# A change to a kernel

A Trainium2 kernel in Tile. Each change is traced through the code before it is run; then its result is given, and at the end why.

## The inputs

From the reference program:

~~~python
D_MODEL = 1024
BATCH = 1
SEQ = 256
DEPTH = 2
N_EVEN = (DEPTH + 1) // 2
N_ODD = DEPTH // 2
HEAD_DIM = 64
CONV_W = 3
A_W = D_MODEL // 2
B_W = D_MODEL - A_W
POOL_WINDOWS = (2, 4, 8, 16)
N_POOL = len(POOL_WINDOWS)
POOL_G = B_W // N_POOL
EV_IN_W = 3 * A_W + B_W
MIX_W = A_W + B_W
H_FOX = D_MODEL // (2 * HEAD_DIM)
H_MOBA = D_MODEL // (2 * HEAD_DIM)
H_ATT = H_FOX + H_MOBA
ATT_W = H_ATT * HEAD_DIM
OD_IN_W = 3 * ATT_W + H_FOX
ATTN_SCALE = HEAD_DIM ** -0.5
FOX_Q_BLOCK = 128
MOBA_BLOCK = 256
MOBA_TOPK = 3
MOBA_Q_CHUNK = 32
T5_BUCKETS = 32
T5_MAX_DIST = 128
FORGET_BIAS_INIT = 2.0
D_FF = 2816
RMS_EPS = 1e-6
kernel_name = "hybrid_conv_pool_fox_moba_trunk"
_drawn_inputs = setup_inputs
def setup_inputs(seed: int = 0) -> dict:
    key = jax.random.key(seed)
    ks = jax.random.split(key, 17)
    f32 = jnp.float32
    def nrm(k, shape, scale):
        return jax.random.normal(k, shape, f32) * scale
    out_scale = (2 * DEPTH) ** -0.5
    return {
        "x": nrm(ks[0], (BATCH, SEQ, D_MODEL), 1.0),
        "mix_norm_g": 1.0 + nrm(ks[1], (DEPTH, D_MODEL), 0.05),
        "ffn_norm_g": 1.0 + nrm(ks[2], (DEPTH, D_MODEL), 0.05),
        "final_norm_g": 1.0 + nrm(ks[3], (D_MODEL,), 0.05),
        "ev_w_in": nrm(ks[4], (N_EVEN, D_MODEL, EV_IN_W), D_MODEL ** -0.5),
        "ev_conv_w": nrm(ks[5], (N_EVEN, CONV_W, A_W), CONV_W ** -0.5),
        "ev_pool_w": nrm(ks[6], (N_EVEN, N_POOL, POOL_G, POOL_G), POOL_G ** -0.5),
        "ev_pool_scale": 1.0 + nrm(ks[7], (N_EVEN, B_W), 0.1),
        "ev_w_out": nrm(ks[8], (N_EVEN, MIX_W, D_MODEL), MIX_W ** -0.5 * out_scale),
        "od_w_in": nrm(ks[9], (N_ODD, D_MODEL, OD_IN_W), D_MODEL ** -0.5),
        "od_b_f": FORGET_BIAS_INIT + nrm(ks[10], (N_ODD, H_FOX), 0.5),
        "od_w_out": nrm(ks[11], (N_ODD, ATT_W, D_MODEL), ATT_W ** -0.5 * out_scale),
        "rel_bias": nrm(ks[12], (T5_BUCKETS, H_MOBA), 0.5),
        "ffn_w_in": nrm(ks[13], (DEPTH, D_MODEL, 2 * D_FF), D_MODEL ** -0.5),
        "ffn_conv_w": nrm(ks[14], (DEPTH, CONV_W, D_FF), CONV_W ** -0.5),
        "ffn_conv_b": nrm(ks[15], (DEPTH, D_FF), 0.02),
        "ffn_w_out": nrm(ks[16], (DEPTH, D_FF, D_MODEL), D_FF ** -0.5 * out_scale),
    }
def setup_inputs(seed=0):
    import zlib
    import numpy as np
    out = dict(_drawn_inputs(seed))
    spreads = {}
    factors = {'od_b_f': 20.175, 'ffn_conv_b': 7.556}
    for name, (base, spread) in spreads.items():
        noise = np.random.default_rng([zlib.crc32(name.encode()), seed]).standard_normal(out[name].shape)
        drawn = base * np.exp(spread * noise) if base else spread * noise
        out[name] = jnp.asarray(drawn.astype(out[name].dtype))
    for name, factor in factors.items():
        out[name] = (out[name] * factor).astype(out[name].dtype)
    return out
~~~

## The kernel

This version passes the check below. Parts that the changes do not touch are left out, as marked.

~~~python
import math
from contextlib import ExitStack
import numpy as np
import concourse.bass as bass
import concourse.tile as tile
from concourse import mybir
from concourse.masks import make_identity
from concourse._compat import with_exitstack
F32 = mybir.dt.float32
F32R = mybir.dt.float32r
AF = mybir.ActivationFunctionType
ALU = mybir.AluOpType
PSUM = bass.MemoryType.PSUM
DRAM = bass.MemoryType.DRAM
P = 128
T = 256
D = 1024
NK = D // P
DFF = 2816
NF = DFF // P
NG = 4
WINDOWS = (2, 4, 8, 16)
PAD = 16
NH = 8
NPAIR = 8
# ... lines 26 to 45 stand in the diff
    psA = pool("psA", 4, space=PSUM)
    psB = pool("psB", 4, space=PSUM)
    order = [4, 5, 6, 7, 0, 1, 2, 3]
    ffn_steps = []
    for f in range(NF):
        ffn_steps.append(("in", f))
        if f >= LAG:
            ffn_steps.append(("out", f - LAG))
    ffn_steps += [("out", f) for f in range(NF - LAG, NF - 2)]
    blocks = []
    def block(key, src, cols, wide):
        blocks.append((key, src, cols, wide))
    def even_out(j):
        block(("eo", j), a["ev_out"][j], D, False)
        block(("eo", j + NG), a["ev_out"][j + NG], D, False)
    for j in range(NG):
        block(("ea", j), a["ev_in"][j, :, 0:2048], 2048, True)
        block(("eb", j), a["ev_in"][j, :, 2048:4096], 2048, True)
        if j == 0:
            block(("pw",), a["ev_pw"], NG * P, False)
        if j >= 2:
            even_out(j - 2)
    even_out(NG - 2)
    even_out(NG - 1)
    def ffn_blocks(l):
        for kind, f in ffn_steps:
            if kind == "in":
                block(("fi", l, f), a["ff_in"][l, f], 2048, True)
            else:
                block(("fo", l, f), a["ff_out"][l, f], D, False)
        for f in (NF - 2, NF - 1):
            block(("fo", l, f), a["ff_out"][l, f], D, False)
    ffn_blocks(0)
    for n in range(2):
        for q in range(2):
            block(("v", n, q), a["od_v"][n, :, q * 2048:(q + 1) * 2048], 2048, True)
        if n == 0:
            block(("wf",), a["od_f"], NK * NH, False)
    for p in order:
        block(("qk", p), a["od_qk"][p], 2048, True)
# ... lines 86 to 120 stand in the diff
    make_identity(nc, ident)
    ones = const.tile([P, 1], F32, name="ones")
    nc.vector.memset(ones, 1.0)
    mhalf = const.tile([P, 2], F32, name="mhalf")
    nc.vector.memset(mhalf, -0.5)
    h = const.tile([P, NK, T], F32, name="h")
    def col(i):
        return vec[:, i:i + 1]
    def new_hg():
        return (hgp.tile([P, NK, T], F32R, tag="hgh", name="hgh"),
                hgp.tile([P, NK, T], F32R, tag="hgl", name="hgl"))
    def scaled_h(hg, b, g0):
        for k in (2 * b, 2 * b + 1):
            scaled_chunk(hg, k, g0)
    def scaled_chunk(hg, k, g0):
        g = col(g0 + k)
        nc.scalar.activation(hg[0][:, k, :], h[:, k, :], AF.Copy, scale=g)
        nc.vector.scalar_tensor_tensor(hg[1][:, k, :], h[:, k, :], g, hg[0].bitcast(F32)[:, k, :],
                                       op0=ALU.mult, op1=ALU.subtract)
# ... lines 140 to 164 stand in the diff
        nc.tensor.matmul(o, wl, xh, start=False, stop=stop, skip_group_check=skip)
    def in_chunk(o, w, base, hg):
        for k in range(NK):
            s = base + k * P
            mm3(o, w[0][:, s:s + P], w[1][:, s:s + P], hg[0][:, k, :], hg[1][:, k, :], k == 0, k == NK - 1)
    def in_pair(z, at, hg):
        for k in range(NK):
# ... lines 172 to 186 stand in the diff
        def __init__(self, ps):
            self.t = [ps.tile([P, 2, T], F32, tag="ps", name=f"acc{b}") for b in range(4)]
            self.first = [True] * NK
        def add(self, dc, w, y, last):
            o = self.t[dc // 2][:, dc % 2, :]
            s = dc * P
            mm3(o, w[0][:, s:s + P], w[1][:, s:s + P], y[0], y[1],
                self.first[dc] and dc % 2 == 0, last, skip=True)
            self.first[dc] = False
        def add_all(self, w, y):
            for dc in range(NK):
                self.add(dc, w, y, False)
    class Stats:
        def __init__(self):
            self.sum = None
        def feed(self, b):
            sq = nrm.tile([P, 2, T], F32, tag="sq", name="sq")
            nc.scalar.activation(sq, h[:, 2 * b:2 * b + 2, :], AF.Square)
            if self.sum is None:
                self.sum = sq
            else:
                s = nrm.tile([P, 2, T], F32, tag="sqs", name="sqs")
                nc.gpsimd.tensor_add(s, self.sum, sq)
                self.sum = s
        def columns(self, ps):
            tot = nrm.tile([P, T], F32, tag="tot", name="tot", bufs=1)
            nc.gpsimd.tensor_add(tot, self.sum[:, 0, :], self.sum[:, 1, :])
            self.p = ps.tile([P, 512], F32, tag="ps", name="pst")
            for i in range(2):
                nc.tensor.matmul(self.p[:, i:i + 1], tot[:, i * P:(i + 1) * P], ones, start=True, stop=True)
            self.rcol = rstd(self.p)
            return self.rcol
        def rows(self):
            for i in range(2):
                nc.tensor.transpose(self.p[:, 256 + i * P:256 + (i + 1) * P],
                                    self.rcol[:, i:i + 1].to_broadcast([P, P]), ident)
            rrow = nrm.tile([P, T], F32, tag="rrow", name="rrow")
            nc.scalar.copy(rrow, self.p[:, 256:512])
            return rrow
    def rstd(p):
        var = nrm.tile([P, 2], F32, tag="var", name="var")
        nc.vector.tensor_scalar(var, p[:, 0:2], 1.0 / D, EPS, op0=ALU.mult, op1=ALU.add)
        rcol = nrm.tile([P, 2], F32, tag="rcol", name="rcol")
        nc.gpsimd.tensor_tensor(rcol, var, mhalf, op=ALU.pow)
        return rcol
    def close(acc, tail, b):
        for dc in (2 * b, 2 * b + 1):
            for i, (w, y) in enumerate(tail):
                acc.add(dc, w, y, i == len(tail) - 1)
        hb = h[:, 2 * b:2 * b + 2, :]
        nc.vector.tensor_add(hb, acc.t[b], hb)
# ... lines 238 to 261 stand in the diff
        nc.gpsimd.memset(lv[:, :, 0:PAD], 0.0)
        ya, yb, pooled = {}, {}, {}
        def at_of(wa, wb, c0):
            def at(k, c):
                w = wa if k < 4 else wb
# ... lines 267 to 281 stand in the diff
                                           op0=ALU.mult, op1=ALU.subtract)
            nc.vector.tensor_mul(pp[:, :w - 1], lv[:, cur, PAD:PAD + w - 1], rc[:, :w - 1])
            nc.vector.tensor_sub(pp[:, :w - 1], pp[:, :w - 1], us[:, :w - 1])
            pooled[j] = split(ev, pp, None, "pp_")
        def pool_map(j):
            zp = psA.tile([P, 2, T], F32, tag="ps", name="zp")
            ph = pooled.pop(j)
# ... lines 289 to 348 stand in the diff
        with tc.tile_pool(name=f"ff{l}", bufs=2) as fp:
            acc = Acc(ps_acc)
            ready = {}
            rrow = None
            z0 = None
            def gate(f, z):
# ... lines 355 to 370 stand in the diff
                if f == 0:
                    def at(k, c):
                        s = c * 1024 + k * P
# ... lines 374 to 390 stand in the diff
            return end(acc, tail)
    rowd = drp.tile([NH, P, 384], F32, name="rowd")
    def t5_rows():
        relb = const.tile([32, NH], F32, name="relb")
        nc.gpsimd.dma_start(relb, a["rel_bias"])
        hot = nrm.tile([P, T], F32, tag="tot", name="hot", bufs=1)
        nc.gpsimd.dma_start(hot[:32, :], a["hot"])
        prow = psA.tile([P, 512], F32, tag="ps", name="prow")
        nc.tensor.matmul(prow[:NH, :T], relb, hot[:32, :], start=True, stop=True)
        row = nrm.tile([P, 2, T], F32, tag="sq", name="row")
        row = row.rearrange("p a b -> p (a b)")[:NH, :384]
        nc.gpsimd.memset(row[:, T:], BIG)
        nc.vector.tensor_copy(row[:, :T], prow[:NH, :T])
        nc.gpsimd.dma_start(rowd, row[:, None, :].to_broadcast([NH, P, 384]))
    st, hg = ffn(0, st, hg, psA, psB, lambda acc, tail: boundary(acc, tail, V_MIX + NK), t5_rows)
    with tc.tile_pool(name="od", bufs=2) as od, tc.tile_pool(name="odc", bufs=1) as odc:
        bf = odc.tile([NH, 1], F32, name="bf")
        nc.gpsimd.dma_start(bf, a["od_b_f"])
        va = [odc.tile([P, D], F32, name=f"va{i}") for i in range(2)]
        def values(n):
            pv = [psA.tile([P, 512], F32, tag="ps", name=f"pv{i}") for i in range(2)]
            for q in range(2):
                w = weights(("v", n, q))
                for kk in range(4):
                    k = q * 4 + kk
                    for i in range(2):
                        xh, xl = (x[:, k, i * P:(i + 1) * P] for x in hg)
                        wh, wl = (x[:, kk * 512:(kk + 1) * 512] for x in w)
                        nc.tensor.matmul(pv[i], xh, wh, start=k == 0, stop=False)
                        nc.tensor.matmul(pv[i], xh, wl, start=False, stop=False)
# ... lines 421 to 427 stand in the diff
        rrow = st.rows()
# ... lines 429 to 439 stand in the diff
        ab = odc.tile([NH, T], F32, name="ab")
# ... lines 441 to 446 stand in the diff
        cur = 0
        for i in range(8):
            s = 1 << i
            nc.gpsimd.tensor_add(fc[:, 1 - cur, P:], fc[:, cur, P:], fc[:, cur, P - s:P + T - s])
            cur = 1 - cur
        fd = drp.tile([NH, T], F32, name="fd")
        nc.gpsimd.dma_start(fd, fc[:, cur, P:])
        values(1)
        fq = odc.tile([P, 2 * NH], F32, name="fq")
        def f_columns():
            pq = psA.tile([P, 512], F32, tag="ps", name="pq")
            for i in range(2):
                nc.tensor.transpose(pq[:, i * NH:(i + 1) * NH], fc[:, cur, P + i * P:P + (i + 1) * P],
                                    ident[:NH, :NH])
            nc.vector.tensor_copy(fq, pq[:, :2 * NH])
        def pair_bias(p):
            b = od.tile([P, 2, T], F32, tag="bias", name="bias", bufs=3)
            if p < 4:
                s = fd[:, :]
                src = bass.AP(tensor=s.tensor, offset=s.offset + 2 * p * T, ap=[[0, P], [T, 2], [1, T]])
            else:
                s = rowd[:, :, :]
                src = bass.AP(tensor=s.tensor, offset=s.offset + 127 + (2 * p - NH) * P * 384,
                              ap=[[383, P], [P * 384, 2], [1, T]])
            nc.sync.dma_start(b, src)
            return b
        def fox_bias(hh, fbh):
            nb = od.tile([P, 384], F32, tag="nb", name="nb")
            nc.gpsimd.tensor_scalar(nb[:, :T], fbh, fq[:, NH + hh:NH + hh + 1], None, op0=ALU.subtract)
            nc.gpsimd.tensor_scalar(nb[:, T:], fbh[:, :P], fq[:, hh:hh + 1], None, op0=ALU.subtract)
            nc.gpsimd.affine_select(nb[:, P:].rearrange("p (a b) -> p a b", a=2),
                                    nb[:, P:].rearrange("p (a b) -> p a b", a=2),
                                    pattern=[[0, 2], [-1, P]], compare_op=ALU.is_ge, fill=BIG, base=0,
                                    channel_multiplier=1)
            return nb[:, :T], nb[:, T:]
        def bias_of(p):
            b = pair_bias(p)
            if p < 4:
                return [fox_bias(2 * p + s, b[:, s, :]) for s in range(2)]
# ... lines 486 to 491 stand in the diff
                kh = qk[s * HD:(s + 1) * HD, 1, :]
                ps = psB.tile([P, 512], F32, tag="ps", name="ps_s")
                nc.tensor.matmul(ps[:, :T], qh[:, P:], kh, start=True, stop=True)
                nc.tensor.matmul(ps[:, T:384], qh[:, :P], kh[:, :P], start=True, stop=True)
                lg = od.tile([P, 384], F32, tag="lg", name="lg")
                mx = od.tile([P, 2], F32, tag="mx", name="mx")
                nc.vector.tensor_tensor_reduce(lg[:, :T], ps[:, :T], n1, 1.0, 3e38, op0=ALU.add, op1=ALU.min,
                                               accum_out=mx[:, 0:1])
                nc.vector.tensor_tensor_reduce(lg[:, T:], ps[:, T:384], n0, 1.0, 3e38, op0=ALU.add, op1=ALU.min,
                                               accum_out=mx[:, 1:2])
                sm = od.tile([P, 2], F32, tag="sm", name="sm")
# ... lines 503 to 513 stand in the diff
            for pr in pr2:
                pt = psB.tile([P, 512], F32, tag="ps", name="ps_t")
                nc.tensor.transpose(pt[:, 0:P], pr[:, T:], ident)
                nc.tensor.transpose(pt[:, P:2 * P], pr[:, 0:P], ident)
                nc.tensor.transpose(pt[:, 2 * P:3 * P], pr[:, P:2 * P], ident)
                ptb = od.tile([P, 384], F32, tag="ptb", name="ptb")
                nc.scalar.copy(ptb, pt[:, :384])
                out2.append(ptb)
            return out2
        def mix(p, ptbs):
            po = psB.tile([P, 512], F32, tag="ps", name="po")
            for s, ptb in enumerate(ptbs):
                hh = 2 * p + s
# ... lines 527 to 533 stand in the diff
            if i == 3:
                f_columns()
            bias = bias_of(p)
            w = weights(("qk", p))
# ... lines 538 to 543 stand in the diff
            if prev is not None:
                ptbs = turn(prev[1])
# ... lines 546 to 557 stand in the diff
        odd_add(2)
        mix(prev[0], ptbs)
        for i in range(3, NPAIR - 2):
            odd_add(i)
        tail = [(weights(("oo", p)), ready[p]) for p in order[-2:]]
        st, hg = boundary(acc, tail, V_FFN + NK)
    def final(acc, tail):
        with tc.tile_pool(name="fin", bufs=1) as fin:
            pt = [psB.tile([P, 512], F32, tag="ps", name=f"fin{n}") for n in range(4)]
            pc = None
            def norm(b):
                nonlocal pc
                sq = nrm.tile([P, 2, T], F32, tag="sq", name="sq")
                nc.scalar.activation(sq, h[:, 2 * b:2 * b + 2, :], AF.Square)
                if pc is None:
                    pc = psA.tile([P, 512], F32, tag="ps", name="pc")
                for c in range(2):
                    k = 2 * b + c
                    for i in range(2):
                        nc.tensor.matmul(pc[:, i:i + 1], sq[:, c, i * P:(i + 1) * P], ones,
                                         start=k == 0 and i == 0, stop=k == NK - 1, skip_group_check=True)
                for c in range(2):
                    k = 2 * b + c
                    hk = fin.tile([P, T], F32, name=f"hk{k}")
                    nc.scalar.activation(hk, h[:, k, :], AF.Copy, scale=col(V_FIN + k))
                    for i in range(2):
                        at = (k % 4) * P
                        nc.tensor.transpose(pt[2 * i + k // 4][:, at:at + P], hk[:, i * P:(i + 1) * P], ident)
            for b in range(4):
                close(acc, tail, b)
                if b >= 1:
                    norm(b - 1)
            norm(3)
            rcol = rstd(pc)
            o = fin.tile([P, 2, D], F32, name="o")
            for n in range(4):
                i, s = n // 2, (n % 2) * 512
                r = rcol[:, i:i + 1]
                if n % 2 == 0:
                    nc.scalar.activation(o[:, i, s:s + 512], pt[n], AF.Copy, scale=r)
                else:
                    nc.vector.tensor_scalar(o[:, i, s:s + 512], pt[n], r, None, op0=ALU.mult)
                (nc.sync if n % 2 == 0 else nc.scalar).dma_start(out[i, :, s:s + 512], o[:, i, s:s + 512])
    ffn(1, st, hg, psB, psA, final)
def _t5_bucket():
    dist = np.arange(T)
    exact = 16
    d = np.maximum(dist, 1).astype(np.float32)
    lg = exact + (np.log(d / np.float32(exact)) / np.float32(math.log(128 / exact)) * np.float32(16)).astype(np.int32)
    return np.where(dist < exact, dist, np.minimum(lg, 31))
def _layout(i):
    def chunks(w):
        k, f = w.shape
        return w.reshape(k // P, P, f // P, P).transpose(2, 1, 0, 3).reshape(f // P, P, k)
    def cols(v):
        return v.reshape(-1, P).T
    a = {}
    a["xt"] = i["x"][0].T.reshape(NK, P, T).transpose(1, 0, 2)
    fcw = i["ffn_conv_w"].reshape(2, 3, NF, P).transpose(3, 0, 2, 1).reshape(P, -1)
    ecw = i["ev_conv_w"][0].reshape(3, NG, P).transpose(2, 1, 0).reshape(P, -1)
    a["vec"] = np.concatenate([cols(i["mix_norm_g"]), cols(i["ffn_norm_g"]), cols(i["final_norm_g"]), ecw,
                               cols(i["ev_pool_scale"][0]), fcw, cols(i["ffn_conv_b"])], axis=1)
    e = chunks(i["ev_w_in"][0])
    e = np.stack([e[12:16], e[4:8], e[8:12], e[0:4]]).reshape(4, NG, P, NK, P)
    a["ev_in"] = e.transpose(1, 2, 3, 0, 4).reshape(NG, P, 4 * D)
    a["ev_pw"] = i["ev_pool_w"][0].transpose(1, 0, 2).reshape(P, NG * P)
    a["ev_out"] = i["ev_w_out"][0].reshape(NK, P, D)
    ff = []
    for l in range(2):
        c = chunks(i["ffn_w_in"][l])
        ff.append(np.concatenate([c[:NF], c[NF:]], axis=2))
    a["ff_in"] = np.stack(ff)
    a["ff_out"] = i["ffn_w_out"].reshape(2, NF, P, D)
    w = i["od_w_in"][0]
    c = chunks(w[:, :2 * D])
    a["od_qk"] = np.concatenate([c[:NK], c[NK:]], axis=2)
    a["od_v"] = w[:, 2 * D:3 * D].reshape(NK, P, 2, 512).transpose(2, 1, 0, 3).reshape(2, P, NK * 512)
    a["od_f"] = w[:, 3 * D:].reshape(NK, P, NH).transpose(1, 0, 2).reshape(P, NK * NH)
    a["od_out"] = i["od_w_out"][0].reshape(NK, P, D)
    a["od_b_f"] = i["od_b_f"].reshape(NH, 1)
# ... lines 638 to 641 left out
    a["rcnt"] = np.broadcast_to((1.0 / np.arange(1, PAD + 1)).astype(np.float32), (P, PAD))
    return a
def kernel(**inputs):
# ... lines 645 to 653 left out
    out = nc.dram_tensor("out", (2, P, D), F32, kind="ExternalOutput").ap()
# ... lines 655 to 657 left out
    return np.asarray(r.results[0]["out"]).reshape(1, T, D)
~~~

## The check

Each version is built for the chip and then run in the instruction-level simulator with its race detector on. The run must end, and the outputs must be finite and agree with the reference within bounds. A version can fail by a data race, a semaphore race, a deadlock, NaN or inf, wrong values, a read of memory that it has not written, or a refusal by the build. The simulator fills memory that was never written with NaN and refuses most reads of bytes that still belong to an earlier tile. Tile gives a tile its slot at its first write; tiles of one tag take their slots in the order in which the code first writes them, while other ready work may be reordered; a deadlock over slots is found when the kernel is built.

## Change 1, to the kernel above

~~~diff
--- before.py
+++ after.py
@@ -26,20 +26,23 @@
 HD = 64
 EPS = 1e-6
 BIG = 1e30
-LOOK = 4
 LAG = 3
-SPLIT = 2048
-PRIO = 100
+WARM = 4
+WIDE = 3
+NARROW = 5
+STAGED = 2
+PIECE = 1024
 V_MIX, V_FFN, V_FIN, V_EC, V_PS, V_FC, V_FB = 0, 16, 32, 40, 52, 56, 188
 V_N = 232
 @with_exitstack
 def trunk(ctx, tc, a, out):
     nc = tc.nc
     pool = lambda name, bufs, **k: ctx.enter_context(tc.tile_pool(name=name, bufs=bufs, **k))
+    ctx.enter_context(tc.manual_schedule())
     const = pool("const", 1)
     stg = pool("stg", 2)
-    wip = pool("wip", 3)
-    wop = pool("wop", 5)
+    wip = pool("wip", WIDE)
+    wop = pool("wop", NARROW)
     hgp = pool("hgp", 1)
     nrm = pool("nrm", 2)
     drp = pool("drp", 1, space=DRAM)
@@ -86,35 +89,69 @@
     for p in order:
         block(("oo", p), a["od_out"][p], D, False)
     ffn_blocks(1)
-    done = {}
-    place = {b[0]: i for i, b in enumerate(blocks)}
-    state = {"next": 0, "used": -1}
-    def block_tiles(i):
-        size = 2048 if blocks[i][3] else D
-        pw = wip if blocks[i][3] else wop
-        st = stg.tile([P, size], F32, tag=f"st{size}", name=f"st{i}")
-        hi = pw.tile([P, size], F32R, tag=f"hi{size}", name=f"hi{i}")
-        lo = pw.tile([P, size], F32R, tag=f"lo{size}", name=f"lo{i}")
-        return st, hi, lo
+    done, staged, live = {}, {}, {True: 0, False: 0}
+    held = []
+    state = {"load": 0, "block": 0, "at": 0}
+    def load():
+        while state["load"] < min(state["block"] + STAGED, len(blocks)):
+            i = state["load"]
+            _, src, cols, wide = blocks[i]
+            size = 2048 if wide else D
+            st = stg.tile([P, size], F32, tag=f"st{size}", name=f"st{i}")
+            nc.sync.dma_start(st[:, :cols], src)
+            staged[i] = st
+            state["load"] += 1
+    def room(wide):
+        return live[wide] < (WIDE if wide else NARROW)
+    def parts(i):
+        wide = blocks[i][3]
+        size = 2048 if wide else D
+        pw = wip if wide else wop
+        live[wide] += 1
+        return (pw.tile([P, size], F32R, tag=f"hi{size}", name=f"hi{i}"),
+                pw.tile([P, size], F32R, tag=f"lo{size}", name=f"lo{i}"))
     def cut(st, hi, lo, s, e):
         nc.scalar.copy(hi[:, s:e], st[:, s:e])
         nc.vector.tensor_sub(lo[:, s:e], st[:, s:e], hi.bitcast(F32)[:, s:e])
-    def emit_block(i):
-        key, src, cols, _ = blocks[i]
-        st, hi, lo = block_tiles(i)
-        nc.sync.dma_start(st[:, :cols], src)
-        step = min(cols, SPLIT)
-        for s in range(0, cols, step):
-            cut(st, hi, lo, s, s + step)
-        done[key] = (hi, lo)
-    def ahead(n=LOOK):
-        while state["next"] < min(state["used"] + 1 + n, len(blocks)):
-            emit_block(state["next"])
-            state["next"] += 1
+    def piece():
+        i = state["block"]
+        if i == len(blocks):
+            return False
+        key, _, cols, wide = blocks[i]
+        if state["at"] == 0:
+            if not room(wide):
+                return False
+            done[key] = parts(i)
+        load()
+        s = state["at"]
+        e = min(cols, s + PIECE)
+        cut(staged[i], *done[key], s, e)
+        state["at"] = e
+        if e == cols:
+            del staged[i]
+            state["block"] += 1
+            state["at"] = 0
+            load()
+        return True
+    def tick(n=1):
+        while n > 0 and piece():
+            n -= 1
     def weights(key):
-        state["used"] = max(state["used"], place[key])
-        ahead(0)
+        while state["block"] <= place[key]:
+            assert piece(), key
+        held.append((key, blocks[place[key]][3]))
         return done.pop(key)
+    def free(keep=()):
+        for key, wide in held:
+            if key not in keep:
+                live[wide] -= 1
+        held[:] = [x for x in held if x[0] in keep]
+    place = {b[0]: i for i, b in enumerate(blocks)}
+    dummy = const.tile([P, T], F32, name="dummy")
+    nc.vector.memset(dummy, 0.0)
+    pw_ = psA.tile([P, 512], F32, tag="ps", name="pwarm")
+    for _ in range(WARM):
+        nc.tensor.matmul(pw_[:, :T], dummy[:, :P], dummy, start=True, stop=True)
     vec = const.tile([P, V_N], F32, name="vec")
     nc.gpsimd.dma_start(vec[:, :NK], a["vec"][:, :NK])
     ident = const.tile([P, P], F32, name="ident")
@@ -140,25 +177,29 @@
     hg = new_hg()
     warm = const.tile([P, 1], F32, name="warm")
     nc.scalar.activation(warm, ones, AF.Square)
-    first = [block_tiles(0), block_tiles(1)]
+    for i in range(2):
+        staged[i] = stg.tile([P, 2048], F32, tag="st2048", name=f"st{i}")
+        done[blocks[i][0]] = parts(i)
+    rc = const.tile([P, PAD], F32, name="rc")
+    cuts = []
     for k in range(NK):
         if k < 2:
             nc.sync.dma_start(h[:, k, :], a["xt"][:, k, :])
         elif k % 2 == 0:
             nc.sync.dma_start(h[:, k:k + 2, :], a["xt"][:, k:k + 2, :])
-        st, hi, lo = first[k // 4]
+        i, at = k // 4, (k % 4) * 512
+        for s, e in ((at, at + 256), (at + 256, at + 512)) if k == 0 else ((at, at + 512),):
+            nc.sync.dma_start(staged[i][:, s:e], blocks[i][1][:, s:e])
+            cuts.append((k, staged[i], *done[blocks[i][0]], s, e))
+    nc.sync.dma_start(vec[:, NK:], a["vec"][:, NK:])
+    nc.sync.dma_start(rc, a["rcnt"])
+    state["load"] = state["block"] = 2
+    load()
+    for k in range(NK):
         scaled_chunk(hg, k, V_MIX)
-        at = (k % 4) * 512
-        for s, e in ((at, at + 256), (at + 256, at + 512)) if k == 0 else ((at, at + 512),):
-            nc.sync.dma_start(st[:, s:e], blocks[k // 4][1][:, s:e])
-            cut(st, hi, lo, s, e)
-    for i in range(2):
-        done[blocks[i][0]] = first[i][1:]
-    nc.sync.dma_start(vec[:, NK:], a["vec"][:, NK:])
-    rc = const.tile([P, PAD], F32, name="rc")
-    nc.sync.dma_start(rc, a["rcnt"])
-    state["next"] = 2
-    ahead(2)
+        for c in cuts:
+            if c[0] == k:
+                cut(*c[1:])
     def mm3(o, wh, wl, xh, xl, start, stop, skip=False):
         nc.tensor.matmul(o, wh, xh, start=start, stop=False, skip_group_check=skip)
         nc.tensor.matmul(o, wh, xl, start=False, stop=False, skip_group_check=skip)
@@ -172,15 +213,19 @@
             for c in range(2):
                 wh, wl = at(k, c)
                 mm3(z[:, c, :], wh, wl, hg[0][:, k, :], hg[1][:, k, :], k == 0 and c == 0, k == NK - 1, skip=True)
-    def split(pool_, src, scale, name, bufs=None):
+    def split(pool_, src, scale, name, bufs=None, between=None):
         kw = {} if bufs is None else {"bufs": bufs}
         hi = pool_.tile([P, T], F32R, tag=name + "h", name=name + "h", **kw)
         lo = pool_.tile([P, T], F32R, tag=name + "l", name=name + "l", **kw)
         if scale is None:
             nc.scalar.copy(hi, src)
+        else:
+            nc.scalar.activation(hi, src, AF.Copy, scale=scale)
+        if between is not None:
+            between()
+        if scale is None:
             nc.vector.tensor_sub(lo, src, hi.bitcast(F32))
         else:
-            nc.scalar.activation(hi, src, AF.Copy, scale=scale)
             nc.vector.scalar_tensor_tensor(lo, src, scale, hi.bitcast(F32), op0=ALU.mult, op1=ALU.subtract)
         return hi, lo
     class Acc:
@@ -238,24 +283,25 @@
     def boundary(acc, tail, g0):
         st = Stats()
         hg = new_hg()
-        with tc.high_priority(offset=PRIO):
-            for b in range(4):
-                close(acc, tail, b)
-                scaled_h(hg, b, g0)
-            for b in range(4):
-                st.feed(b)
-        ahead()
+        for b in range(4):
+            close(acc, tail, b)
+            scaled_h(hg, b, g0)
+            st.feed(b)
+        free()
+        tick(99)
         return st, hg
-    def conv3(t, u, w0, bias=None):
+    def conv_a(t, u, w0, bias=None):
         if bias is None:
             nc.scalar.activation(t, u, AF.Copy, scale=col(w0 + 2))
         else:
             nc.scalar.activation(t, u, AF.Identity, scale=col(w0 + 2), bias=bias)
+    def conv_b(t, u, w0):
         nc.vector.scalar_tensor_tensor(t[:, 1:], u[:, :T - 1], col(w0 + 1), t[:, 1:], op0=ALU.mult, op1=ALU.add)
         nc.vector.scalar_tensor_tensor(t[:, 2:], u[:, :T - 2], col(w0), t[:, 2:], op0=ALU.mult, op1=ALU.add)
     st = Stats()
     for b in range(4):
         st.feed(b)
+        tick()
     with tc.tile_pool(name="ev", bufs=2) as ev, tc.tile_pool(name="evc", bufs=1) as evc:
         n_lv = sum(i + 2 for i in range(NG))
         lv = evc.tile([P, n_lv, PAD + T], F32, name="lv")
@@ -267,15 +313,15 @@
                 s = (k % 4) * 512 + (c0 + c) * P
                 return w[0][:, s:s + P], w[1][:, s:s + P]
             return at
-        def pool_half(j, z):
-            lv_at = sum(i + 2 for i in range(j))
-            us = lv[:, lv_at, PAD:]
-            nc.vector.tensor_mul(us, z, rrow)
-            cur = lv_at
+        def pool_sums(j, z):
+            at = sum(i + 2 for i in range(j))
+            nc.vector.tensor_mul(lv[:, at, PAD:], z, rrow)
             for i in range(j + 1):
                 s = 1 << i
-                nc.gpsimd.tensor_add(lv[:, cur + 1, PAD:], lv[:, cur, PAD:], lv[:, cur, PAD - s:PAD + T - s])
-                cur += 1
+                nc.gpsimd.tensor_add(lv[:, at + i + 1, PAD:], lv[:, at + i, PAD:], lv[:, at + i, PAD - s:PAD + T - s])
+        def pool_less(j):
+            at = sum(i + 2 for i in range(j))
+            us, cur = lv[:, at, PAD:], at + j + 1
             w = WINDOWS[j]
             pp = ev.tile([P, T], F32, tag="pp", name="pp")
             nc.vector.scalar_tensor_tensor(pp[:, w - 1:], lv[:, cur, PAD + w - 1:], 1.0 / w, us[:, w - 1:],
@@ -289,60 +335,71 @@
             mm3(zp[:, 0, :], pwb[0][:, j * P:(j + 1) * P], pwb[1][:, j * P:(j + 1) * P], ph[0], ph[1], True, True)
             yb[j] = split(ev, zp[:, 0, :], col(V_PS + j), "yb", bufs=4)
         def conv_half(j, zx, zy):
-            cs = ev.tile([P, T], F32, tag="cs", name="cs")
-            nc.vector.tensor_mul(cs, zx[:, 1, :], rrow2)
             cv = ev.tile([P, T], F32, tag="cv", name="cv")
-            nc.vector.tensor_mul(cv, zy[:, 0, :], cs)
+            nc.vector.tensor_mul(cv, zx[:, 1, :], rrow2)
+            nc.vector.tensor_mul(cv, zy[:, 0, :], cv)
+            t = ev.tile([P, T], F32, tag="t", name="t")
+            conv_a(t, cv, V_EC + 3 * j)
             gb = ev.tile([P, T], F32, tag="gb", name="gb")
             nc.vector.tensor_mul(gb, zy[:, 1, :], rrow)
-            t = ev.tile([P, T], F32, tag="t", name="t")
-            conv3(t, cv, V_EC + 3 * j)
+            conv_b(t, cv, V_EC + 3 * j)
             y = ev.tile([P, T], F32, tag="y", name="y")
             nc.vector.tensor_mul(y, t, gb)
-            ya[j] = split(ev, y, None, "ya", bufs=4)
+            ya[j] = split(ev, y, None, "ya", bufs=4, between=tick)
         def even_add(j):
             acc.add_all(weights(("eo", j)), ya[j])
             acc.add_all(weights(("eo", j + NG)), yb[j])
+            free(keep=[("pw",)] if j < NG - 2 else [])
+            tick(99)
         acc = None
         for j in range(NG):
             wa, wb = weights(("ea", j)), weights(("eb", j))
             zx = psA.tile([P, 2, T], F32, tag="ps", name="zx")
+            ax, ay = at_of(wa, wb, 0), at_of(wa, wb, 2)
             if j == 0:
                 zy = psA.tile([P, 2, T], F32, tag="ps", name="zy")
-                ax, ay = at_of(wa, wb, 0), at_of(wa, wb, 2)
                 for k in range(NK):
                     for c in range(4):
                         z, at = (zx, ax) if c < 2 else (zy, ay)
                         wh, wl = at(k, c % 2)
                         mm3(z[:, c % 2, :], wh, wl, hg[0][:, k, :], hg[1][:, k, :], k == 0 and c % 2 == 0,
                             k == NK - 1, skip=True)
+                free()
+                pwb = weights(("pw",))
+                tick(99)
+                zx0, zy0 = zx, zy
+                continue
+            in_pair(zx, ax, hg)
+            if j == 1:
                 st.columns(psA)
-                pwb = weights(("pw",))
-                zx0, zy0 = zx, zy
-                ahead()
-                continue
-            in_pair(zx, at_of(wa, wb, 0), hg)
+                tick(2)
+            else:
+                pool_sums(j, zx[:, 0, :])
+                pool_map(j - 1)
+            zy = psA.tile([P, 2, T], F32, tag="ps", name="zy")
+            in_pair(zy, ay, hg)
+            free(keep=[("pw",)])
             if j == 1:
                 rrow = st.rows()
                 rrow2 = evc.tile([P, T], F32, name="rrow2")
                 nc.vector.tensor_mul(rrow2, rrow, rrow)
-                pool_half(0, zx0[:, 0, :])
+                pool_sums(0, zx0[:, 0, :])
+                pool_sums(1, zx[:, 0, :])
+                pool_less(0)
                 conv_half(0, zx0, zy0)
-            pool_half(j, zx[:, 0, :])
-            zy = psA.tile([P, 2, T], F32, tag="ps", name="zy")
-            in_pair(zy, at_of(wa, wb, 2), hg)
+            tick(1)
+            pool_less(j)
             conv_half(j, zx, zy)
-            ahead()
-            pool_map(j - 1)
+            tick(99)
             if j == 1:
+                pool_map(0)
                 continue
             if acc is None:
                 acc = Acc(psB)
             even_add(j - 2)
-            ahead()
         pool_map(NG - 1)
+        free()
         even_add(NG - 2)
-        ahead()
         tail = [(weights(("eo", NG - 1)), ya[NG - 1]), (weights(("eo", 2 * NG - 1)), yb[NG - 1])]
         st, hg = boundary(acc, tail, V_FFN)
     def ffn(l, st, hg, ps_z, ps_acc, end, aside=None):
@@ -355,16 +412,20 @@
                 zs = fp.tile([P, 2, T], F32, tag="zs", name="zs")
                 nc.vector.tensor_mul(zs, z, rrow[:, None, :].to_broadcast([P, 2, T]))
                 t = fp.tile([P, T], F32, tag="t", name="t")
-                conv3(t, zs[:, 0, :], V_FC + (l * NF + f) * 3, bias=col(V_FB + l * NF + f))
+                conv_a(t, zs[:, 0, :], V_FC + (l * NF + f) * 3, bias=col(V_FB + l * NF + f))
+                tick()
+                conv_b(t, zs[:, 0, :], V_FC + (l * NF + f) * 3)
                 s = fp.tile([P, T], F32, tag="s", name="s")
                 nc.scalar.activation(s, t, AF.Silu)
+                tick()
                 y = fp.tile([P, T], F32, tag="y", name="y")
                 nc.vector.tensor_mul(y, s, zs[:, 1, :])
-                ready[f] = split(fp, y, None, "y_", bufs=5)
+                ready[f] = split(fp, y, None, "y_", bufs=5, between=tick)
             for kind, f in ffn_steps:
                 if kind == "out":
                     acc.add_all(weights(("fo", l, f)), ready.pop(f))
-                    ahead()
+                    free()
+                    tick(99)
                     continue
                 w = weights(("fi", l, f))
                 z = ps_z.tile([P, 2, T], F32, tag="ps", name="z")
@@ -374,17 +435,20 @@
                         return w[0][:, s:s + P], w[1][:, s:s + P]
                     in_pair(z, at, hg)
                     z0 = z
-                    ahead()
+                    free()
+                    tick(99)
                     continue
                 in_chunk(z[:, 0, :], w, 0, hg)
                 if f == 1:
                     st.columns(ps_z)
+                    tick(2)
                 in_chunk(z[:, 1, :], w, 1024, hg)
+                free()
                 if f == 1:
                     rrow = st.rows()
                     gate(0, z0)
                 gate(f, z)
-                ahead()
+                tick(99)
                 if aside is not None and f == 6:
                     aside()
             tail = [(weights(("fo", l, k)), ready.pop(k)) for k in (NF - 2, NF - 1)]
@@ -421,7 +485,9 @@
                         nc.tensor.matmul(pv[i], xl, wh, start=False, stop=k == NK - 1)
                     if n == 0 and k == 5:
                         st.columns(psA)
-                ahead()
+                        tick(2)
+                free()
+                tick(99)
             for i in range(2):
                 nc.scalar.activation(va[i][:, n * 512:(n + 1) * 512], pv[i], AF.Copy, scale=st.rcol[:, i:i + 1])
         values(0)
@@ -429,11 +495,11 @@
         rq = odc.tile([P, T], F32, name="rq")
         nc.vector.tensor_scalar(rq, rrow, -(HD ** -0.5), None, op0=ALU.mult)
         wf = weights(("wf",))
-        ahead()
         pf = psA.tile([P, 512], F32, tag="ps", name="pf")
         for k in range(NK):
             mm3(pf[:NH, :T], wf[0][:, k * NH:(k + 1) * NH], wf[1][:, k * NH:(k + 1) * NH],
                 hg[0][:, k, :], hg[1][:, k, :], k == 0, k == NK - 1)
+        free()
         xg = odc.tile([NH, T], F32, name="xg")
         nc.vector.tensor_mul(xg, pf[:NH, :T], rrow[:NH, :])
         nc.vector.tensor_scalar(xg, xg, bf, None, op0=ALU.add)
@@ -441,6 +507,7 @@
         nc.vector.scalar_tensor_tensor(ab, xg, -1.0, xg, op0=ALU.mult, op1=ALU.max)
         nc.scalar.activation(ab, ab, AF.Exp, scale=-1.0)
         nc.scalar.activation(ab, ab, AF.Ln, bias=1.0)
+        tick(2)
         fc = odc.tile([NH, 2, P + T], F32, name="fc")
         nc.gpsimd.memset(fc[:, :, :P], 0.0)
         nc.vector.scalar_tensor_tensor(fc[:, 0, P:], xg, 0.0, ab, op0=ALU.min, op1=ALU.subtract)
@@ -486,6 +553,7 @@
             return [(b[:, s, :], b[:, s, P:]) for s in range(2)]
         def scores(qk, bias):
             pr2 = []
+            sums = []
             for s in range(2):
                 n1, n0 = bias[s]
                 qh = qk[s * HD:(s + 1) * HD, 0, :]
@@ -503,11 +571,14 @@
                 pr = od.tile([P, 384], F32, tag="pr", name="pr", bufs=4)
                 nc.scalar.activation(pr[:, :T], lg[:, :T], AF.Exp, scale=-1.0, bias=mx[:, 0:1], accum_out=sm[:, 0:1])
                 nc.scalar.activation(pr[:, T:], lg[:, T:], AF.Exp, scale=-1.0, bias=mx[:, 1:2], accum_out=sm[:, 1:2])
+                sums.append(sm)
+                pr2.append(pr)
+            tick()
+            for sm, pr in zip(sums, pr2):
                 rs = od.tile([P, 2], F32, tag="rs", name="rs")
                 nc.vector.reciprocal(rs, sm)
                 nc.vector.tensor_scalar(pr[:, :T], pr[:, :T], rs[:, 0:1], None, op0=ALU.mult)
                 nc.vector.tensor_scalar(pr[:, T:], pr[:, T:], rs[:, 1:2], None, op0=ALU.mult)
-                pr2.append(pr)
             return pr2
         def turn(pr2):
             out2 = []
@@ -527,7 +598,7 @@
                 o = po[s * HD:(s + 1) * HD]
                 nc.tensor.matmul(o[:, :T], va[0][:, hh * HD:(hh + 1) * HD], ptb[:, :T], start=True, stop=False)
                 nc.tensor.matmul(o[:, P:T], va[1][:, hh * HD:(hh + 1) * HD], ptb[:, T:], start=False, stop=True)
-            ready[p] = split(od, po[:, :T], None, "yo", bufs=8)
+            ready[p] = split(od, po[:, :T], None, "yo", bufs=8, between=tick)
         ready = {}
         prev = None
         for i, p in enumerate(order):
@@ -538,6 +609,7 @@
             z = psA.tile([P, 2, T], F32, tag="ps", name="zq")
             in_chunk(z[:, 0, :], w, 0, hg)
             in_chunk(z[:, 1, :], w, 1024, hg)
+            free()
             qk = od.tile([P, 2, T], F32, tag="qk", name="qk")
             nc.vector.tensor_mul(qk[:, 0, :], z[:, 0, :], rq)
             nc.vector.tensor_mul(qk[:, 1, :], z[:, 1, :], rrow)
@@ -546,12 +618,13 @@
             pr2 = scores(qk, bias)
             if prev is not None:
                 mix(prev[0], ptbs)
-            ahead()
+            tick(99)
             prev = (p, pr2)
         acc = Acc(psA)
         def odd_add(i):
             acc.add_all(weights(("oo", order[i])), ready[order[i]])
-            ahead()
+            free()
+            tick(99)
         odd_add(0)
         odd_add(1)
         ptbs = turn(prev[1])
~~~

### Trace

1. Hunks in order.
- Constants: `WARM`, `WIDE`=3, `NARROW`=5, `STAGED`=2, `PIECE`=1024. `tc.manual_schedule()` is entered. Pool depths of `wip` and `wop` stay 3 and 5.
- `load`/`piece`/`tick`/`weights`/`free` replace `ahead`, touching tags `st*`, `hi*`, `lo*`. A `dummy` tile and a `pwarm` tile of `psA` tag `ps` are added.
- Start-up: all DMAs are issued first, then `load()`, then the cuts.
- `split` gets `between`; `boundary` loses `high_priority`; `conv3` becomes `conv_a` and `conv_b`.
- Even layer: `pool_half` becomes `pool_sums` and `pool_less`. `st.columns` moves from j=0 to j=1, and `st.rows` moves behind the second `in_pair` of j=1.
- FFN, odd layer, scores, mix: `free` and `tick` calls are placed, and the reciprocal is moved behind a `tick`.

2. Block list: 0 ea0, 1 eb0, 2 pw, 3 ea1, 4 eb1, 5 ea2, 6 eb2, 7 eo0, 8 eo4, 9 ea3, 10 eb3, 11 eo1, 12 eo5, and so on. Start-up takes `parts(0)` and `parts(1)`, so `live[True]` is 2. `place` is set before any call of `weights`, so the name is bound.

3. Does the early `load()` over-book `st2048`? That tag has two slots, held by st0 and st1. `load()` with block=2 stages block 2 (tag `st1024`) and block 3 (tag `st2048`, a third tile). Its DMA needs st0 released, and st0's readers are `cut(*c[1:])`, written below it. On the engine queues this is no cycle: of the sync DMAs those cuts wait only for ones issued earlier, while the block-3 DMA waits on the sync queue behind all of them. Whether the builder under `manual_schedule` accepts a slot whose release is traced later is not visible in the printed lines. This place stays open as a possible refusal or deadlock, not a certain one.

4. Warm matmuls: `dummy` is memset on the vector engine before they read it. `dummy` is F32, [P,P] stationary and [P,256] moving, and the output `pw_[:, :T]` lies in one bank. Nobody reads `pwarm`, so its release follows the fourth matmul. Legal.

5. Slot accounting of weights, first trips. At j=0, `weights(("ea",0))` and `weights(("eb",0))` come from `done`. After the products `free()` brings `live[True]` to 0. `weights(("pw",))` cuts block 2, so `live[False]` is 1. `tick(99)` cuts blocks 3, 4 and 5 and stops at block 6, because `room(True)` is 3 < 3. At j=1, ea1 and eb1 are in `done`, so no assertion fires. `tick(2)` after `st.columns` finds no room and returns. `free(keep=[("pw",)])` comes after both `in_pair` calls, the last readers of ea1 and eb1. This accounting holds.

6. Next the PSUM accounting, which has no counter. `psA` has 4 slots and the one tag `ps`. Each [P,2,T] F32 tile is 2·256·4 = 2048 bytes, one whole bank. `psB` has the other four, so all eight banks are booked.

7. Run the first writes of `psA` by hand.
- `pwarm`: slot 0, free once its matmuls are done.
- j=0: `zx` and `zy` are written by the 96 matmuls and saved by `zx0, zy0 = zx, zy`; then `continue`. Nothing reads them yet.
- j=1: `zx` is written by `in_pair(zx, ax, hg)`. Three are live: zx0, zy0, zx1.
- j=1: `st.columns(psA)` writes `pst`, the fourth live tile, which takes the slot of `pwarm`.
- j=1: `zy = psA.tile(...)`, then `in_pair(zy, ay, hg)` is its first write. A fifth slot is asked for.

8. Can one of the four be released before that write?
- zx0: its readers are `pool_sums(0, zx0[:, 0, :])` and `conv_half(0, zx0, zy0)`, both reading `rrow` or `rrow2`.
- zy0: read in `conv_half(0, ...)`. `nc.vector.tensor_mul(cv, zy[:, 0, :], cv)` needs `cv` from `rrow2`, and the gate product needs `rrow`.
- zx1: read by `pool_sums(1, zx[:, 0, :])` and `conv_half(1, ...)`, again with `rrow`.
- pst: `rows()` transposes into `self.p[:, 256 + i * P:...]`, and `nc.scalar.copy(rrow, self.p[:, 256:512])` reads it.
All of these hang on `rrow = st.rows()`, printed below `in_pair(zy, ay, hg)`.

9. Could the transposes of `rows` pass the stalled matmul? They are TensorE instructions. The kernel has entered `manual_schedule`, and the whole rewrite places work by hand, so the written order is taken as the engine's order. The Trainium skill's TensorE page states that only LDWEIGHTS is pulled ahead, while matmuls start and complete in program order; a transpose is a matmul in transpose mode. So the first matmul into zy1 waits for a bank. The bank waits for a reader of `rrow`, `rrow` waits for the transposes, and those stand behind that matmul on the same queue. The cycle is closed.

10. Was this cycle there before? The earlier code ran `st.columns` at j=0, giving zx0, zy0, pst. At j=1 it added zx1, making four. It then called `st.rows()`, `pool_half(0, ...)`, `conv_half(0, ...)` and `pool_half(j, ...)` before `zy = psA.tile`. Three tiles could be released before the fifth first write. The move of `rows` behind `in_pair(zy)` removes exactly that.

11. The same shape in the FFN: z0, z of f=1 and `pst` are three tiles of `ps_z`; `rows` follows without a further tile, so 3 ≤ 4. In `values(0)`: pv0, pv1, pst, three again, and `rows` comes before `pf`. Neither blocks.

12. Other hunks briefly. `cv` multiplied in place has equal input and output patterns, and Tile orders that pair. In `scores`, `pr` has bufs=4: two of `prev` and two new, and `sm` has two slots for two live tiles. In `gate`, `between=tick` comes after `hi` is written and touches only weight tags. `free(keep=...)` drops `pw` only after `pool_map(NG - 1)`, its last reader. No wrong index was found.

13. Weighing. The cycle over the four `psA` banks at j=1 needs no special timing; it follows from counting on every run in written order. The over-booked `st2048` slot of step 3, if the builder objects, is the same class. Either is found while slots are assigned at build, before any value exists. What remains uncertain is only whether `manual_schedule` really keeps the written order on TensorE. The forecast is a slot deadlock.

Verdict before the run: it deadlocks (chance of passing: 5 in 100).

### Result

The version deadlocked.

~~~text
DeadlockException: Deadlock detected!
Tile zy_375 (needed by I-376, InstMatmult from kernel.py::204) is waiting for a slot of tag 'ps' of pool 'psA' (bufs=4); all of that tag's slots are held by pst_368, zx_203, zx_317, zy_204.
Tile st10_499 (needed by I-500, InstDMACopy from kernel.py::101) is waiting for a slot of tag 'st2048' of pool 'stg' (bufs=2); all of that tag's slots are held by st6_307, st9_492.
If the tiles on a line above must be live at the same time, raise bufs= for their tag or give some of them another tag.
  line 728, in kernel: with tile.TileContext(nc) as tc:
~~~

## Trying a fix

Steps 7 to 9 found it: `zy_375` is the fifth `psA` claim, and `zx_203`, `zy_204`, `zx_317` and `pst_368` need the later `rows`. `st10_499` waits behind it for `st6_307`'s cuts. `psB` is idle until `Acc(psB)`, so `pst` can go there, preserving the reordering.

~~~diff
--- before.py
+++ after.py
@@ -372,5 +372,5 @@
             in_pair(zx, ax, hg)
             if j == 1:
-                st.columns(psA)
+                st.columns(psB)
                 tick(2)
             else:
~~~

At j=1 `psA` then holds zx0, zy0, zx1 and zy1: four tiles for four slots. `rows` runs on `pst` in `psB`, and its `rrow` lets the vector readers release them before `pool_map(0)`. `Acc(psB)` needs all four `psB` slots at j=2, after the copy has released `pst`. Later weight and PSUM counts stay within their pools. What remains is a fault in the odd layer or second FFN that the deadlock hid. Chance of passing: 89 in 100.

The patched version passed the check.

The pass confirms that the four-slot count for zx0, zy0, zx1 and zy1 builds, that the `st2048` wait goes with it, and that no later fault was hidden; the patched version was not run on a chip. Moving `pst` to `psB` cures the fault and gives up no part of the change: `rows` stays behind `in_pair(zy, ay, hg)`. No hunk was tested alone.

## Why change 1 failed

The deciding rule is that a tile takes its slot at its first write and a tag has only `bufs` slots, so when all of them are held, the last reader or writer of one holder must be able to run before the next first write. The check's statement and the message give it. Before the change, `st.rows()`, `pool_half(0, ...)` and `conv_half(0, ...)` stood before the first write of the second `zy`.

On a chip. The build stops while the instructions are being ordered, so no program exists and nothing reaches a chip.

The trace in hindsight. Steps 7 to 9 decided the case, and step 10 names the move that closed the cycle. Step 5 is false in its details, though not in its outcome. It skips the four `tick()` calls after `st.feed(b)` at start-up: with `live[True]` at 2 they cut block 2 and then the two pieces of block 3, and the fourth finds no room for block 4. So the `free()` of j=0 brings `live[True]` to 1, not 0, `weights(("pw",))` finds block 2 already cut, and `tick(99)` cuts only blocks 4 and 5 before it stops at block 6. The state that it reaches, with blocks 3, 4 and 5 cut and `live[True]` at 3, is right all the same.

Step 9 took it as given that `manual_schedule` keeps the written order on TensorE; the deadlock is consistent with that but does not print the rule. Step 3's open doubt is settled by the patched version, which keeps the same early `load()` and builds, so the third `st2048` tile before the cuts is no fault. The slot counts of step 11 stand in the patched version.

To carry over. When a change moves the step that lets held PSUM tiles be read, such as `st.rows()`, past another tile's first write in a manually ordered kernel, count the live tiles of that tag at that write against `bufs`. Include the statistics tile. If all slots are held, check that the last reader of one holder can run without anything that is queued behind that write. A release that is written later is harmless where it does not depend on the waiting instruction or on anything that is queued behind it, as with the early `load()` of step 3.
